# Sharing the high-part weight rounding of the steady per-head turns between GpSimd and ScalarE

A Trainium2 kernel in raw Bass, reviewed for correctness before it was run.

## The reference

~~~python
import math
import jax, jax.numpy as jnp
from jax import lax
import numpy as np
D_MODEL = 1024
BATCH = 1
SEQ = 512
DEPTH = 1
N_HEADS_A = D_MODEL // 128
HEAD_DIM_A = 64
A_QK_WIDTH = N_HEADS_A * 2 * HEAD_DIM_A
A_V_WIDTH = N_HEADS_A * 2 * HEAD_DIM_A
N_HEADS_B = D_MODEL // 128
DK_B = 128
DV_B = 128
B_QK_WIDTH = N_HEADS_B * DK_B
B_V_WIDTH = N_HEADS_B * DV_B
CONV_B = 4
CHUNK_B = 64
N_BRANCH = 2
D_FF = ((8 * D_MODEL // 3 + 127) // 128) * 128
CONV_FF = 3
D_PLE = 256
N_BUCKETS = 32
MAX_DISTANCE = 128
Q_BLOCK = 128
EPS = 1e-6
NEG_INF = -1e30
SPLITS = (A_QK_WIDTH, A_QK_WIDTH, A_V_WIDTH, B_QK_WIDTH, B_QK_WIDTH, B_V_WIDTH, B_V_WIDTH, N_HEADS_B, N_HEADS_B, N_BRANCH * D_MODEL)
D_IN = sum(SPLITS)
kernel_name = "hybrid_diffattn_gdn_convffn_block"
def rmsnorm(x, g):
    xf = x.astype(jnp.float32)
    y = xf * lax.rsqrt(jnp.mean(xf * xf, axis=-1, keepdims=True) + EPS)
    return (y * g.astype(jnp.float32)).astype(x.dtype)
def l2norm(x):
    xf = x.astype(jnp.float32)
    return xf * lax.rsqrt(jnp.sum(xf * xf, axis=-1, keepdims=True) + EPS)
def causal_dwconv(x, w):
    K = w.shape[0]
    S = x.shape[1]
    xp = jnp.pad(x, ((0, 0), (K - 1, 0), (0, 0)))
    y = xp[:, 0:S] * w[0]
    for j in range(1, K):
        y = y + xp[:, j:j + S] * w[j]
    return y
def rel_bucket(rel):
    n = jnp.maximum(rel, 0)
    max_exact = N_BUCKETS // 2
    nf = jnp.maximum(n, 1).astype(jnp.float32)
    large = max_exact + (jnp.log(nf / max_exact) / math.log(MAX_DISTANCE / max_exact) * (N_BUCKETS - max_exact)).astype(jnp.int32)
    large = jnp.minimum(large, N_BUCKETS - 1)
    return jnp.where(n < max_exact, n, large)
def diff_attention(q, k, v, lam, bias_table):
    B, S, H, _, d = q.shape
    nb = S // Q_BLOCK
    qb = q.reshape(B, nb, Q_BLOCK, H, 2, d).transpose(1, 0, 2, 3, 4, 5)
    k_pos = jnp.arange(S)
    def block(args):
        idx, q_blk = args
        q_pos = idx * Q_BLOCK + jnp.arange(Q_BLOCK)
        rel = q_pos[:, None] - k_pos[None, :]
        bias = bias_table[rel_bucket(rel)].astype(jnp.float32).transpose(2, 0, 1)
        logits = jnp.einsum('bqhjd,bkhjd->bhjqk', q_blk, k, preferred_element_type=jnp.float32)
        logits = logits + bias[None, :, None]
        logits = jnp.where((rel >= 0)[None, None, None], logits, NEG_INF)
        probs = jax.nn.softmax(logits, axis=-1)
        w = probs[:, :, 0] - lam * probs[:, :, 1]
        return jnp.einsum('bhqk,bkhe->bqhe', w.astype(v.dtype), v)
    out = lax.map(block, (jnp.arange(nb), qb))
    return out.transpose(1, 0, 2, 3, 4).reshape(B, S, H, 2 * d)
def gated_delta_rule(q, k, v, g, beta):
    B, S, H, dk = q.shape
    dv = v.shape[-1]
    C = CHUNK_B
    N = S // C
    def to_chunks(t):
        return t.reshape(B, N, C, H, t.shape[-1]).transpose(1, 0, 3, 2, 4)
    q, k, v = to_chunks(q), to_chunks(k), to_chunks(v)
    g = jnp.cumsum(g.reshape(B, N, C, H).transpose(1, 0, 3, 2), axis=-1)
    beta = beta.reshape(B, N, C, H).transpose(1, 0, 3, 2)
    tril = jnp.tril(jnp.ones((C, C), dtype=bool))
    strict = jnp.tril(jnp.ones((C, C), dtype=bool), -1)
    decay = jnp.exp(jnp.where(tril, g[..., :, None] - g[..., None, :], -jnp.inf))
    k_beta = k * beta[..., None]
    v_beta = v * beta[..., None]
    kkT = jnp.einsum('nbhid,nbhjd->nbhij', k_beta, k)
    A = jnp.eye(C, dtype=jnp.float32) + jnp.where(strict, kkT * decay, 0.0)
    rhs = jnp.concatenate([v_beta, k_beta * jnp.exp(g)[..., None]], axis=-1)
    sol = lax.linalg.triangular_solve(A, rhs, left_side=True, lower=True, unit_diagonal=True)
    u = sol[..., :dv]
    w = sol[..., dv:]
    attn_intra = jnp.where(tril, jnp.einsum('nbhid,nbhjd->nbhij', q, k) * decay, 0.0)
    def step(state, inp):
        q_c, k_c, u_c, w_c, g_c, a_c = inp
        v_new = u_c - w_c @ state
        o = (q_c * jnp.exp(g_c)[..., None]) @ state + a_c @ v_new
        g_last = g_c[..., -1]
        k_dec = k_c * jnp.exp(g_last[..., None] - g_c)[..., None]
        state = state * jnp.exp(g_last)[..., None, None] + jnp.swapaxes(k_dec, -1, -2) @ v_new
        return state, o
    s0 = jnp.zeros((B, H, dk, dv), dtype=jnp.float32)
    _, o = lax.scan(step, s0, (q, k, u, w, g, attn_intra))
    return o.transpose(1, 0, 3, 2, 4).reshape(B, S, H, dv)
def setup_inputs(seed: int = 0) -> dict:
    key = jax.random.key(seed)
    ks = jax.random.split(key, 26)
    f32 = jnp.float32
    nrm = lambda k, shape, s: jax.random.normal(k, shape, f32) * s
    gain = lambda k, shape: 1.0 + 0.02 * jax.random.normal(k, shape, f32)
    dt = jnp.exp(jax.random.uniform(ks[10], (DEPTH, N_HEADS_B), f32, math.log(1e-3), math.log(1e-1)))
    return {
        "x": nrm(ks[0], (BATCH, SEQ, D_MODEL), 1.0),
        "p": nrm(ks[1], (DEPTH, BATCH, SEQ, D_PLE), 1.0),
        "w_in": nrm(ks[2], (DEPTH, D_MODEL, D_IN), D_MODEL ** -0.5),
        "attn_norm": gain(ks[3], (DEPTH, D_MODEL)),
        "qnorm_a": gain(ks[4], (DEPTH, HEAD_DIM_A)),
        "knorm_a": gain(ks[5], (DEPTH, HEAD_DIM_A)),
        "lam_a": nrm(ks[6], (DEPTH, 4, HEAD_DIM_A), 0.1),
        "subln_a": gain(ks[7], (DEPTH, 2 * HEAD_DIM_A)),
        "rel_bias": nrm(ks[8], (N_BUCKETS, N_HEADS_A), 0.3),
        "conv_b": nrm(ks[9], (DEPTH, CONV_B, 2 * B_QK_WIDTH + B_V_WIDTH), CONV_B ** -0.5),
        "a_log_b": jnp.log(jax.random.uniform(ks[11], (DEPTH, N_HEADS_B), f32, 1.0, 16.0)),
        "dt_bias_b": dt + jnp.log(-jnp.expm1(-dt)),
        "onorm_b": gain(ks[12], (DEPTH, DV_B)),
        "w_br_a": nrm(ks[13], (DEPTH, A_V_WIDTH, D_MODEL), A_V_WIDTH ** -0.5),
        "w_br_b": nrm(ks[14], (DEPTH, B_V_WIDTH, D_MODEL), B_V_WIDTH ** -0.5),
        "w_out": nrm(ks[15], (DEPTH, D_MODEL, D_MODEL), D_MODEL ** -0.5),
        "ffn_norm": gain(ks[16], (DEPTH, D_MODEL)),
        "w_up": nrm(ks[17], (DEPTH, D_MODEL, 2 * D_FF), D_MODEL ** -0.5),
        "conv_ff": nrm(ks[18], (DEPTH, CONV_FF, 2 * D_FF), CONV_FF ** -0.5),
        "conv_ff_bias": nrm(ks[19], (DEPTH, 2 * D_FF), 0.01),
        "w_down": nrm(ks[20], (DEPTH, D_FF, D_MODEL), D_FF ** -0.5),
        "ple_norm": gain(ks[21], (DEPTH, D_MODEL)),
        "w_ple_gate": nrm(ks[22], (DEPTH, D_MODEL, D_MODEL), D_MODEL ** -0.5),
        "w_ple_proj": nrm(ks[23], (DEPTH, D_PLE, D_MODEL), D_PLE ** -0.5),
    }
def reference(x, p, w_in, attn_norm, qnorm_a, knorm_a, lam_a, subln_a, rel_bias, conv_b, a_log_b, dt_bias_b, onorm_b, w_br_a, w_br_b, w_out, ffn_norm, w_up, conv_ff, conv_ff_bias, w_down, ple_norm, w_ple_gate, w_ple_proj):
    Bsz, S, _ = x.shape
    cuts = np.cumsum(SPLITS)[:-1].tolist()
    for i in range(DEPTH):
        lam_init = 0.8 - 0.6 * math.exp(-0.3 * i)
        h = rmsnorm(x, attn_norm[i])
        proj = h @ w_in[i]
        qa, ka, va, qb, kb, vb, zb, bb, ab, gl = jnp.split(proj, cuts, axis=-1)
        qa = rmsnorm(qa.reshape(Bsz, S, N_HEADS_A, 2, HEAD_DIM_A), qnorm_a[i]) * (HEAD_DIM_A ** -0.5)
        ka = rmsnorm(ka.reshape(Bsz, S, N_HEADS_A, 2, HEAD_DIM_A), knorm_a[i])
        lq = lam_a[i].astype(jnp.float32)
        lam = jnp.exp(jnp.sum(lq[0] * lq[1])) - jnp.exp(jnp.sum(lq[2] * lq[3])) + lam_init
        oa = diff_attention(qa, ka, va.reshape(Bsz, S, N_HEADS_A, 2 * HEAD_DIM_A), lam, rel_bias)
        oa = (rmsnorm(oa, subln_a[i]) * (1.0 - lam_init)).reshape(Bsz, S, A_V_WIDTH)
        qkv = jax.nn.silu(causal_dwconv(jnp.concatenate([qb, kb, vb], axis=-1), conv_b[i]))
        qb, kb, vb = jnp.split(qkv, [B_QK_WIDTH, 2 * B_QK_WIDTH], axis=-1)
        qb = l2norm(qb.reshape(Bsz, S, N_HEADS_B, DK_B)) * (DK_B ** -0.5)
        kb = l2norm(kb.reshape(Bsz, S, N_HEADS_B, DK_B))
        vb = vb.reshape(Bsz, S, N_HEADS_B, DV_B).astype(jnp.float32)
        beta = jax.nn.sigmoid(bb.astype(jnp.float32))
        g = -jnp.exp(a_log_b[i].astype(jnp.float32)) * jax.nn.softplus(ab.astype(jnp.float32) + dt_bias_b[i].astype(jnp.float32))
        ob = gated_delta_rule(qb, kb, vb, g, beta).astype(x.dtype)
        ob = (rmsnorm(ob, onorm_b[i]) * jax.nn.silu(zb.reshape(Bsz, S, N_HEADS_B, DV_B))).reshape(Bsz, S, B_V_WIDTH)
        gates = jax.nn.sigmoid(gl.reshape(Bsz, S, N_BRANCH, D_MODEL))
        mixed = gates[:, :, 0] * (oa @ w_br_a[i]) + gates[:, :, 1] * (ob @ w_br_b[i])
        x = x + mixed @ w_out[i]
        h = rmsnorm(x, ffn_norm[i])
        u = causal_dwconv(h @ w_up[i], conv_ff[i]) + conv_ff_bias[i]
        ug, uv = jnp.split(u, 2, axis=-1)
        x = x + (jax.nn.silu(ug) * uv) @ w_down[i]
        h = rmsnorm(x, ple_norm[i])
        x = x + jax.nn.sigmoid(h @ w_ple_gate[i]) * (p[i] @ w_ple_proj[i])
    return x
_drawn_inputs = setup_inputs
def setup_inputs(seed=0):
    import zlib
    import numpy as np
    out = dict(_drawn_inputs(seed))
    spreads = {}
    factors = {'attn_norm': 3.555,
     'qnorm_a': 7.974,
     'knorm_a': 6.906,
     'subln_a': 52.531,
     'onorm_b': 42.52,
     'ffn_norm': 12.279,
     'conv_ff_bias': 24.311,
     'ple_norm': 200.0,
     'rel_bias': 4.738,
     'p': 8.0,
     'w_ple_gate': 8.0,
     'w_ple_proj': 8.0}
    for name, (base, spread) in spreads.items():
        noise = np.random.default_rng([zlib.crc32(name.encode()), seed]).standard_normal(out[name].shape)
        drawn = base * np.exp(spread * noise) if base else spread * noise
        out[name] = __import__('jax').numpy.asarray(drawn.astype(out[name].dtype))
    for name, factor in factors.items():
        out[name] = (out[name] * factor).astype(out[name].dtype)
    return out
~~~

## The kernel before

This version passed the check below.

Parts that the change does not touch are left out, as marked.

~~~python
import math
from contextlib import ExitStack
import numpy as np
import concourse.bass as bass
from concourse import mybir
F32 = mybir.dt.float32
F32R = mybir.dt.float32r
ALU = mybir.AluOpType
ACT = mybir.ActivationFunctionType
AX_X = mybir.AxisListType.X
P = 128
T = 512
NT = T // P
D = 1024
KD = D // P
H = 8
HEAD = 64
SUB = 32
ROWS = 4 * H
STEPS = ((2, 3, 1, 8, 1, 8, 1, 9), ((1, 1), (1, 1, 1), (1, 1, 1), (1, 1, 1)))
STEPS_FIRST = ((2, 4, 1, 9, 1, 8, 1, 8), ((1, 1), (1, 1, 1), (1, 1, 1), (1, 1, 1)))
STEPS_LATE = ((2, 3, 1, 7, 1, 8, 1, 8), ((0, 0), (1, 1, 1), (1, 1, 1), (1, 1, 1)))
STEPS_LAST = ((2, 3, 2, 7, 1, 5, 1, 3), ((1, 1), (2, 2, 2), (2, 2, 2), (2, 2, 2)))
FF = 2816
KF = FF // P
PLE = 256
KP = PLE // P
PIECE = 2
EPS = 1e-6
NEG = -1e30
LAM_INIT = 0.8 - 0.6 * math.exp(0.0)
COLS = {"qa": 0, "ka": D, "va": 2 * D, "qb": 3 * D, "kb": 4 * D, "vb": 5 * D, "zb": 6 * D,
        "ba": 7 * D, "g0": 7 * D + 16, "g1": 8 * D + 16}
C_ID, C_FLIP, C_CUM, C_HALF, C_ONES, C_MASK, C_HOT = 0, 1, 2, 3, 4, 5, 6
CONST_COLS = C_HOT * P + 384
LINE = 384
PA_ATTN, PA_FFN, PA_PLE, PA_CONV, PA_QN, PA_KN, PA_SUB, PA_ON = 0, 8, 16, 24, 120, 121, 122, 123
PA_TAP = (128, 128 + 44, 256)
PA_FBIAS = 256 + 44
# ... lines 40 to 81 left out
FIRST = ("qa", "ka", "va")
TURN = ("qb", "vb", "qa", "ka", "va", "zb")
LATE = ("qb", "vb", "zb")
KEY_BANKS = (5, 6, 7)
HEAD_BANKS = (1, 0, 2)
AHEAD = {"qa": 2, "ka": 2, "va": 2, "qb": 1, "vb": 1, "zb": 1}
class Stream:
    def __init__(self):
        self.count, self.slot, self.bank = 0, {}, {3: 1}
        self.ba = Segment(self, 1, [0], [0])
        def heads(n):
            k = self.count - 1
            return Segment(self, 1, [(self.count + i) % 4 for i in range(n)], [HEAD_BANKS[(k + i) % 3] for i in range(n)])
        self.keys = heads(H)
        self.first = heads(len(FIRST))
        self.lead = heads(len(TURN))
        self.heads = [heads(len(TURN)) for _ in range(H - 2)]
        self.late = heads(len(LATE))
        slots, four = [(self.count + i) % 4 for i in range(4)], [0, 1, 2, 3]
        self.mix_a = Segment(self, KD // 2, slots, [2, 1, 3, 0])
# ... lines 102 to 111 left out
FFN_PARTS = (8, 8, 6)
FFN_FIRST = (0, 8, 16)
FFN_ORDER = (("up", 0), ("up", 1), ("down", 0), ("up", 2), ("down", 1), ("down", 2))
FFN_HALF = (0, 1, 0)
def build(nc, x, p, w_in, attn_norm, qnorm_a, knorm_a, lam_a, subln_a, rel_bias, conv_b, a_log_b,
# ... lines 117 to 120 left out
    with ctx:
        def sb(name, shape, dt=F32, stack=ctx):
            return stack.enter_context(nc.sbuf_tensor(name, shape, dt))
        sems = {}
        def sem(name):
            if name not in sems:
                sems[name] = ctx.enter_context(nc.semaphore(name))
# ... lines 128 to 140 left out
        LOW, UP = slice(0, HEAD), slice(HEAD, P)
# ... lines 142 to 235 left out
        bank = [ctx.enter_context(nc.psum_tensor(f"bank{b}", [P, T], F32)) for b in range(8)]
# ... lines 237 to 243 left out
        dram_rows = nc.dram_tensor("cum_rows_out", (NT * H, P), F32, kind="Internal").ap()
        dram_line = nc.dram_tensor("bias_line", (H, LINE), F32, kind="Internal").ap()
# ... lines 246 to 277 left out
        IN_BANKS = (3, 4, 5, 1, 2, 7)
        @block.sync
        def _(sp):
            def load(c, w, col0, k=KD, row0=0):
                if not isinstance(c.number, int):
                    split = sp.to_reg(c.number - 3)
                    sp.wait_ge(sem("consts_in"), 16)
                    sp.wait_ge(low_ready, split)
                elif c.number > 3:
                    sp.wait_ge(low_ready, c.number - 3)
# ... lines 288 to 326 left out
            key_rows(1)
            for n in range(5, H):
                load(stream.keys.at(n), w_in0, COLS["kb"] + n * P)
                key_rows(n - 3)
            for n, name in enumerate(FIRST):
                load(stream.first.at(n), w_in0, COLS[name])
                key_rows(n + 5)
            for n, name in enumerate(TURN):
                load(stream.lead.at(n), w_in0, COLS[name] + (AHEAD[name] - 1) * P)
                if n == 0:
                    rows_of(0)
            for h in range(H - 2):
                for n, name in enumerate(TURN):
                    if n == 2:
                        rows_of(h + 1)
                    load(stream.heads[h].at(n), w_in0, h * P + (COLS[name] + AHEAD[name] * P))
            for n, name in enumerate(LATE):
                if n == 1:
                    rows_of(H - 1)
                load(stream.late.at(n), w_in0, COLS[name] + (H - 2 + AHEAD[name]) * P)
            for seg, gate, branch in ((stream.mix_a, COLS["g0"], bra0), (stream.mix_b, COLS["g1"], brb0)):
                with sp.Fori(0, KD // 2) as n:
                    for q in range(2):
                        load(seg.at(q, n), w_in0, n * (2 * P) + (gate + q * P))
                    for q in range(2):
                        load(seg.at(2 + q, n), branch, n * (2 * P) + q * P)
            sp.wait_ge(sem("ob_done"), H + 1)
            for t in range(NT):
                sp.dma_start(x_back[:, t, :], x[0, t * P:(t + 1) * P, :]).then_inc(sem("x_back_in"), 16)
            with sp.Fori(0, KD // 4) as n:
                for q in range(4):
                    load(stream.out.at(q, n), wout0, n * (4 * P) + q * P)
            for name, part in FFN_ORDER:
                if name == "up":
                    with sp.Fori(0, FFN_PARTS[part] // 2) as n:
                        for q in range(4):
                            first = (FFN_FIRST[part] + q // 2) * P + (q % 2) * FF
                            load(stream.up[part].at(q, n), w_up0, n * (2 * P) + first)
                    if part == 0:
                        sp.wait_ge(product_ready, stream.up[0].first)
                        sp.dma_start(p_tok[:, :, :], p[0, 0].rearrange("(t q) c -> q t c", q=P)).then_inc(sem("p_in"), 16)
                else:
                    with sp.Fori(0, KD // 4) as n:
                        for q in range(4):
                            load(stream.down[part].at(q, n), w_down0, n * (4 * P) + q * P,
                                 FFN_PARTS[part], FFN_FIRST[part] * P)
            with sp.Fori(0, KD // 2) as n:
                for q in range(4):
                    c = stream.ple.at(q, n)
                    if q % 2 == 0:
                        load(c, gate0, n * (2 * P) + (q // 2) * P)
                    else:
                        load(c, proj0, n * (2 * P) + (q // 2) * P, KP)
            with sp.Fori(0, KD - 1) as n:
                sp.wait_ge(sem("y_ready"), n + 1)
                sp.dma_start(out[0, :, bass.ds(n * P, P)].rearrange("(t p) c -> p t c", p=P),
                             y_tok[:, :, bass.ds(n * P, P)]).then_inc(sem("stored"), 16)
            for half_ in range(2):
                ts = slice(2 * half_, 2 * half_ + 2)
                sp.wait_ge(sem("y_ready"), KD + half_)
                sp.dma_start(out[0, half_ * T // 2:(half_ + 1) * T // 2, (KD - 1) * P:D].rearrange("(t p) c -> p t c", p=P),
                             y_tok[:, ts, (KD - 1) * P:D]).then_inc(sem("stored"), 16)
            sp.wait_ge(sem("stored"), 16 * (KD + 1))
        @block.gpsimd
        def _(pool):
            def split(c, k=KD):
                pool.wait_ge(high_ready, c.number + 1)
                for k0 in range(0, k, PIECE):
                    ks = slice(k0, min(k0 + PIECE, k))
                    ins = pool.tensor_tensor(wlo[c.slot][:, ks, :], raw[c.slot][:, ks, :],
                                             whi[c.slot][:, ks, :].bitcast(F32), ALU.subtract)
                ins.then_inc(low_ready, 1)
            def both(c):
                if isinstance(c.number, int):
                    come, multiplied = c.arrival * 16, c.number - 3
                else:
                    come, multiplied = pool.to_reg(c.arrival * 16), pool.to_reg(c.number - 3)
                    pool.wait_ge(sem("consts_in"), 16)
                pool.wait_ge(arrived[c.slot], come)
                if not isinstance(multiplied, int) or multiplied > 0:
                    pool.wait_ge(product_ready, multiplied)
                pool.tensor_copy(whi[c.slot][:, :, :], raw[c.slot][:, :, :]).then_inc(high_ready, 1)
                split(c)
            pool.memset(o_a[:, 1:H + 1, :], 0.0).then_inc(sem("xf_set"), 1)
            for c in [stream.ba.at(0)] + [stream.keys.at(n) for n in range(H)]:
                both(c)
            for c in [stream.first.at(n) for n in range(len(FIRST))] + [stream.lead.at(n) for n in range(len(TURN))]:
                both(c)
            for h in range(H - 2):
                for n in range(len(TURN)):
                    both(stream.heads[h].at(n))
                    if h == 0 and n == 0:
                        pool.wait_ge(sem("turned_back"), 2)
                        pool.wait_ge(low_ready, stream.heads[0].at(0).number + 1)
                        for b in range(2):
                            pool.tensor_copy(xf[strip(b), :, strip(b)], li[strip(b), :, :]).then_inc(sem("xf_set"), 1)
                            pool.wait_ge(sem("xf_set"), b + 2)
            for n in range(len(LATE)):
                both(stream.late.at(n))
            for n in range(13):
                both(stream.mix_a.at(n))
            for n in range(13, 16):
                split(stream.mix_a.at(n))
            segments = [(stream.mix_b, [KD] * 4), (stream.out, [KD] * 4)]
            for name, part in FFN_ORDER:
                if name == "up":
                    segments.append((stream.up[part], [KD] * 4))
                else:
                    segments.append((stream.down[part], [FFN_PARTS[part]] * 4))
            segments.append((stream.ple, [KD, KP] * 2))
            for seg, ks in segments:
                with pool.Fori(0, seg.turns) as n:
                    for q in range(4):
                        split(seg.at(q, n), ks[q])
        @block.tensor
        def _(pe):
            for name in ("a_turned", "a_scores"):
                pe.sem_inc(sem(name), 1)
            def gemm(c, x_hi, x_lo, k=KD, x0=0, more=None, ready=None):
                pe.wait_ge(low_ready, c.number + 1)
                if not isinstance(c.uses, int) or c.uses > 0:
                    pe.wait_ge(bank_free[c.bank], c.uses)
                acc = bank[c.bank][:, :]
                for i in range(k):
                    if ready is not None:
                        pe.wait_ge(sem(ready[0]), ready[1] + i + 1)
                    for n, (w, xx) in enumerate(((whi, x_hi), (whi, x_lo), (wlo, x_hi))):
                        last = i == k - 1 and n == 2
                        mm = pe.matmul(acc, w[c.slot][:, i, :], xx[:, x0 + i, :],
                                       start=(i == 0 and n == 0), stop=last)
                    if i < k - 1:
                        yield
                if more is not None:
                    mm = more(acc)
                mm.then_inc(product_ready, 1)
                yield
            def run(*gens):
                for g in gens:
                    for _ in g:
                        pass
            class Fill:
                def __init__(self, *gens):
                    self.gens = list(gens)
                def step(self, n=1):
                    for _ in range(n):
                        while self.gens:
                            try:
                                next(self.gens[0])
                                break
                            except StopIteration:
                                self.gens.pop(0)
                def rest(self):
                    while self.gens:
                        self.step()
            pe.wait_ge(sem("consts_in"), 16)
            for t in range(NT):
                if t == NT - 1:
                    pe.wait_ge(sem("params_in"), 16 * 13)
                    pe.transpose(bank[0][:, 0:124], prow[0:124, 0, :], ident[0:124, 0:124])
                    pe.transpose(bank[0][:, P:P + 88], prow[0:88, 1, :], ident[0:88, 0:88])
                    pe.transpose(bank[0][:, 2 * P:2 * P + 88], prow[0:88, 2, :],
                                 ident[0:88, 0:88]).then_inc(sem("params_T"), 1)
                pe.wait_ge(sem("x_normed"), t + 1)
                for c in range(len(IN_BANKS)):
                    mm = pe.transpose(bank[IN_BANKS[c]][:, t * P:(t + 1) * P], x_tok[:, t, c * P:(c + 1) * P], ident)
                    if t == NT - 1:
                        mm.then_inc(sem("x_T"), 1)
            pe.wait_ge(sem("lines_in"), 16 * 2)
            pe.wait_ge(sem("eps_set"), 4)
            pe.matmul(bank[6][0:H, 0:LINE], tab[:, :], hot[:, :], start=True, stop=True).then_inc(sem("line_mm"), 1)
            for c in range(len(IN_BANKS), KD):
                pe.wait_ge(sem("h_split"), c - len(IN_BANKS) + 1)
                for t in range(NT):
                    mm = pe.transpose(bank[IN_BANKS[c % len(IN_BANKS)]][:, t * P:(t + 1) * P], x_tok[:, t, c * P:(c + 1) * P], ident)
                mm.then_inc(sem("x_T"), 1)
            run(gemm(stream.ba.at(0), hn_hi, hn_lo, ready=("h_split", 0)))
            f = Fill(*[gemm(stream.keys.at(n), hn_hi, hn_lo) for n in range(H)],
                     *[gemm(stream.first.at(n), hn_hi, hn_lo) for n in range(len(FIRST))])
            f.step(2)
            pe.wait_ge(sem("ba_gates"), 1)
            for t in range(NT):
# ... lines 508 to 615 left out
            HALF = ROWS // 2
# ... lines 617 to 687 left out
            def turn(h, at, fill, attention=True, more_a=True, steps=STEPS):
# ... lines 689 to 705 left out
                mm.then_inc(sem("qk"), 1)
                if h > 0 and not halves_ob(h - 1):
                    ob_sum(h - 1)
                f.step(before[1] - 2 if h == 0 else before[1])
                if h > 0 and halves_ob(h - 1):
                    ob_sum(h - 1)
                if h == 0:
# ... lines 713 to 759 left out
                for t in range(NT):
# ... lines 761 to 769 left out
                    pe.wait_ge(sem("vnew"), h * NT + (t + 1))
                    if t == 0 and h > 0:
                        pe.wait_ge(sem("ob_sum_read"), h)
                    if t < NT - 1:
                        pe.matmul(bank[5][:, 0:P], kdec[:, t, :], us[:, t, :], start=True, stop=True).then_inc(sem("kv"), 1)
                    if t == 0 and attention:
                        pe.wait_ge(sem("k_copied"), a + 1)
                    mm = pe.matmul(bank[6][:, ts], us[:, t, :], at_[:, t, :], start=(t == 0), stop=True, skip_group_check=True)
                    if t == NT - 1:
                        mm.then_inc(sem("ob_mm"), 1)
                    f.step(scan[t][1])
                    if t == 0 and attention:
                        attend(a)
                    if attention and t == (1 if halves_oa(a) else 2):
                        attention_sum(a)
                    if t == 2 and more_a:
                        qk_sum(h + 2, 1, at("ka"))
                if attention:
# ... lines 788 to 794 left out
            for h in range(H - 2):
                turn(h, place(stream.heads[h], TURN), fill_of(stream.heads[h], TURN), steps=STEPS if h > 0 else STEPS_FIRST)
            turn(H - 2, place(stream.late, LATE), fill_of(stream.late, LATE) + [gemm(stream.mix_a.at(q, 0), hn_hi, hn_lo) for q in range(2)],
                 more_a=False, steps=STEPS_LATE)
# ... lines 799 to 882 left out
        def _(act):
# ... lines 884 to 891 left out
            def rsqrt(dst, src, scale, name, value):
                link(nc.scalar.activation(dst, src, ACT.Ln, bias=sm[:, 28:29], scale=scale))
                done(nc.scalar.activation(dst, dst, ACT.Exp, scale=-0.5), name, value)
            def high(c):
                act.wait_ge(arrived[c.slot], c.arrival * 16)
                if not isinstance(c.number, int) or c.number > 3:
# ... lines 898 to 986 left out
            def silu_exp(h, n):
                s = silu[h % 2 if n == 1 else 0][:, :]
                wait(act, *stage("b_conv", h, n))
                if n == 1 and h > 1:
                    act.wait_ge(sem("k_silu"), h - 1)
                if n == 0:
# ... lines 993 to 1044 left out
                if h > 1:
                    act.wait_ge(sem("lower"), h - 1)
                for t in range(NT):
                    ins = nc.scalar.activation(decs[h % 2][:, t, :], crows[h % 2][:, t, :], ACT.Relu,
                                               bias=gates[:, G_CUM, t, h:h + 1], scale=-1.0)
                done(ins, "key_rows_read", h + 1)
                done(nc.scalar.activation(decs[h % 2][:, :, :], decs[h % 2][:, :, :], ACT.Exp, scale=-1.0), "key_dec", h + 1)
            def diagonals(h):
                m = slice(h * NT, (h + 1) * NT)
                act.wait_ge(sem("lower"), h + 1)
                nc.scalar.activation(dd[strip(1), m, 0:SUB], dd[strip(1), m, SUB:2 * SUB], ACT.Copy)
                done(nc.scalar.activation(dd[strip(3), m, 0:SUB], dd[strip(3), m, SUB:2 * SUB], ACT.Copy), "diagonals", h + 1)
            def place_rows():
                act.wait_ge(sem("xf_set"), 1)
                act.wait_ge(sem("turned_back"), 1)
                for b in (1, 0):
                    done(nc.scalar.activation(xf[strip(b), :, HEAD + SUB * b:HEAD + SUB * (b + 1)], dd[strip(b), :, 0:SUB], ACT.Copy),
                         "placed", 2 - b)
            def pair_sign(g):
                b, m = (5, 7)[g], slice(g * ROWS // 2, (g + 1) * ROWS // 2)
                act.wait_ge(sem("inverse_x"), g + 1)
                nc.scalar.activation(xf[strip(0), m, SUB:2 * SUB], groups(b, SUB)[strip(0), :, :], ACT.Copy, scale=-1.0)
                done(nc.scalar.activation(xf[strip(2), m, 3 * SUB:P], groups(b, SUB)[strip(2), :, :], ACT.Copy, scale=-1.0),
                     "placed", 3 + g)
            def place_columns():
                act.wait_ge(sem("turned_back"), 2)
                for b in (2, 3):
                    done(nc.scalar.activation(xf[strip(b), :, strip(b)], li[strip(b), :, :], ACT.Copy), "placed", b + 3)
            def half_take(g):
                b = (5, 7)[g % 2]
                act.wait_ge(sem("inverse_x"), g + 3)
                done(nc.scalar.activation(xf[LOW, 8 * g:8 * g + 8, UP], groups(b, HEAD)[LOW, :, :], ACT.Copy, scale=-1.0),
                     "xf_ready", g + 1)
            def first_decay():
                act.wait_ge(sem("rows_in"), 16)
                for t in range(NT):
                    ins = nc.scalar.activation(dec[:, t, :], crow[:, t, :], ACT.Relu,
                                               bias=gates[:, G_CUM, t, 0:1], scale=-1.0)
                done(ins, "rows_read", 1)
                done(nc.scalar.activation(dec[:, :, :], dec[:, :, :], ACT.Exp, scale=-1.0), "dec", 1)
            def attention_square(h):
                act.wait_ge(sem("a_out"), h + 1)
                done(nc.scalar.activation(pr[1][:, :], bank[3][:, :], ACT.Square), "oa_sq", h + 1)
                if halves_oa(h):
                    done(nc.scalar.activation(o_high[:, :], pr[1][:, :], ACT.Copy), "o_sq_high", count_oa(h))
            def attention_root(h):
                act.wait_ge(sem("oa_sum"), h + 1)
                rsqrt(pr[1][:, :], bank[4][:, :], 1.0 / P, "oa_r", h + 1)
            def pair_copy(g):
                b = (5, 7)[g]
                act.wait_ge(sem("inverse_u"), g + 1)
                m = slice(g * ROWS // 2, (g + 1) * ROWS // 2)
                nc.scalar.activation(dd[strip(1), m, 0:SUB], groups(b, SUB)[strip(1), :, :], ACT.Copy)
                done(nc.scalar.activation(dd[strip(3), m, 0:SUB], groups(b, SUB)[strip(3), :, :], ACT.Copy), "inverse_ui", g + 1)
            def half_copy(g):
                b = (5, 7)[g % 2]
                act.wait_ge(sem("inverse_u"), g + 3)
                done(nc.scalar.activation(lt6[UP, 8 * g:8 * g + 8, :], groups(b, HEAD)[UP, :, :], ACT.Copy), "inverse_ui", g + 3)
            def lead_turn(at):
                softmax(0, 0)
                keep_w(0, 0)
                first_tap(0, 0, at("qb"))
                softmax(0, 1)
                keep_w(0, 1)
                first_tap(0, 2, at("vb"))
                head_exps(0)
                softmax(0, 2)
                silu_exp(0, 0)
                keep_w(0, 2)
                k_copy(0)
                prep_qk(1, 0, at("qa"))
                softmax(0, 3)
                silu_exp(0, 2)
                keep_w(0, 3)
                v_copy(0)
                prep_r(1, 0, at("qa"))
                first_decay()
                attention_square(0)
                prep_qk(1, 1, at("ka"))
                square_q(0)
                attention_root(0)
                prep_r(1, 1, at("ka"))
                prep_v(1, at("va"))
                place_rows()
            def high_a(chunks):
                for k in chunks:
                    act.wait_ge(sem("oa_done"), k + 2)
                    done(nc.scalar.activation(oa_hi[:, k, :], o_a[:, k, :], ACT.Copy), "o_high", k + 1)
            def turn(h, at, gate_at, attention=True, more_a=True):
                a = h + 1
                if not attention:
                    high_a(range(H - 1, H))
                if attention:
                    softmax(a, 0)
                if h > 0:
                    ob_r(h - 1)
                if h == 0:
                    pair_copy(0)
                    pair_copy(1)
                if attention:
                    keep_w(a, 0)
                gate_z(h, gate_at("zb"))
                if attention:
                    first_tap(a, 0, at("qb"))
                    softmax(a, 1)
                    if h == 0:
                        pair_sign(0)
                        pair_sign(1)
                    keep_w(a, 1)
                    if h == 0:
                        place_columns()
                    silu_exp(a, 0)
                    if h < H // 2:
                        half_copy(h)
                    softmax(a, 2)
                    first_tap(a, 2, at("vb"))
                    head_exps(a)
                    keep_w(a, 2)
                    if h < H // 2:
                        half_take(h)
                    k_copy(a)
                    if more_a:
                        prep_qk(h + 2, 0, at("qa"))
                    square_q(a)
                    softmax(a, 3)
                    silu_exp(a, 2)
                    keep_w(a, 3)
                    v_copy(a)
                    if more_a:
                        prep_r(h + 2, 0, at("qa"))
                    if not more_a:
                        high_a(range(2))
                    attention_square(a)
                    if more_a:
                        prep_qk(h + 2, 1, at("ka"))
                    decay_exp(a)
                    if not more_a:
                        high_a(range(2, 4))
                    attention_root(a)
                    if not more_a:
                        high_a(range(4, H - 1))
                else:
                    gate_a(0)
                    gate_a(1)
                if more_a:
                    prep_r(h + 2, 1, at("ka"))
                act.wait_ge(sem("ob_mm"), h + 1)
                if h > 0:
                    act.wait_ge(sem("ob_done"), h + 1)
                done(nc.scalar.activation(sqo[:, :], bank[6][:, :], ACT.Square), "ob_sq", h + 1)
                if more_a:
                    prep_v(h + 2, at("va"))
                if halves_ob(h):
                    ob_high(h)
                if not attention:
                    gate_a(2)
                    gate_a(3)
            def gate_a(n):
                c, g = stream.mix_a.at(n % 2, n // 2), sqr[n % 2][:, :]
                act.wait_ge(product_ready, c.number + 1)
                if n >= 2:
                    act.wait_ge(sem("ga_used"), n - 1)
                done(nc.scalar.activation(g, bank[c.bank][:, :], ACT.Exp, scale=-1.0), bank_free[c.bank], c.uses + 1)
                link(nc.scalar.activation(g, g, ACT.Ln, bias=sm[:, 29:30]))
                done(nc.scalar.activation(g, g, ACT.Exp, scale=-1.0), "ga_made", n + 1)
            def place(seg, names, h=0):
                return lambda name: seg.at(names.index(name), h)
            first_tap(0, 1, stream.keys.at(0))
            for h in range(H):
                if h == 1:
                    act.wait_ge(sem("g_cum"), 1)
                    link(nc.scalar.activation(plane(G_EXP), plane(G_CUM), ACT.Exp))
                    act.wait_ge(sem("g_cum"), 2)
                    link(nc.scalar.activation(plane(G_KD), plane(G_T), ACT.Exp))
                silu_exp(h, 1)
                if h < H - 1:
                    first_tap(h + 1, 1, stream.keys.at(h + 1))
                if h > 1:
                    diagonals(h - 2)
                for k in ((), (0, 1))[h] if h < 2 else (h,):
                    key_decay(k)
            prep_qk(0, 0, stream.first.at(0))
            diagonals(H - 2)
            diagonals(H - 1)
            prep_r(0, 0, stream.first.at(0))
            prep_qk(0, 1, stream.first.at(1))
            key_norms()
            prep_r(0, 1, stream.first.at(1))
            prep_v(0, stream.first.at(2))
            places = [place(stream.lead, TURN)] + [place(stream.heads[h], TURN) for h in range(H - 2)] + [place(stream.late, LATE)]
            lead_turn(places[0])
            for h in range(H - 2):
                turn(h, places[h + 1], places[h])
            turn(H - 2, places[H - 1], places[H - 2], more_a=False)
            turn(H - 1, None, places[H - 1], attention=False, more_a=False)
            ob_r(H - 1)
            def mix(seg, n, made, used, ahead, own=2):
                for q in range(2):
                    c = seg.at(q, n)
                    act.wait_ge(product_ready, c.number + 1)
                    act.wait_ge(sem(used), n * 2 + (q - 1 + ahead))
                    done(nc.scalar.activation(sg[q][:, :], bank[c.bank][:, :], ACT.Sigmoid), bank_free[c.bank], c.uses + 1)
                    act.sem_inc(sem(made), 1)
                    if q < own:
                        high(seg.at(q + 3, n))
                if own == 0:
                    act.wait_ge(low_ready, seg.at(5, n).number)
                for q in range(2, 4):
                    high(seg.at(q + 3, n))
            act.wait_ge(sem("ga_used"), 4)
            mix(stream.mix_a, 2, "ga_made", "ga_used", 0, own=0)
            act.wait_ge(sem("ob_done"), H + 1)
            for k in range(H):
                done(nc.scalar.activation(ob_hi[:, k, :], o_b[:, k, :], ACT.Copy), "o_high", H + k + 1)
            with act.Fori(3, KD // 2) as n:
                mix(stream.mix_a, n, "ga_made", "ga_used", 0)
            act.wait_ge(sem("ga_used"), KD)
            with act.Fori(0, KD // 2) as n:
                mix(stream.mix_b, n, "gb_made", "gb_used", 2)
            def split_x1(stage, n, gain):
                act.wait_ge(sem("x1_ready"), stage * KD + n + 1)
                done(nc.scalar.activation(hn_hi[:, n, :], x1[:, n, :], ACT.Copy, scale=pt[:, gain + n:gain + n + 1]),
                     "n_high", stage * KD + n + 1)
                if n >= 2:
                    act.wait_ge(sem("n_acc"), stage * (KD - 1) + max(n - 2, 1))
                s = (sqn, (s0, tn))[stage][n % 2]
                done(nc.scalar.activation(s[:, :], x1[:, n, :], ACT.Square), "n_sq", stage * KD + n + 1)
            for n in range(KD):
                split_x1(0, n, PA_FFN)
                high(stream.out.at(n + 3))
            def norm_r(stage):
                act.preload_act_table_set("natural_log_exp_and_others")
                act.wait_ge(sem("n_acc"), (stage + 1) * (KD - 1))
                done(nc.scalar.activation(fa_hi[:, 8, :], rs[:, :], ACT.Copy), "n_rs_high", stage + 1)
                act.wait_ge(sem("n_sum"), stage + 1)
                rsqrt(rs[:, :], bank[4][:, :], 1.0 / D, "n_r", stage + 1)
            norm_r(0)
            act.preload_act_table_set("sigmoid_and_others")
            for name, part in FFN_ORDER:
                if name == "up":
                    seg = stream.up[part]
                    for pair in range(FFN_PARTS[part]):
                        f = FFN_FIRST[part] + pair
                        for q, u, v in ((0, u0, vr0), (1, u1, vr1)):
                            high(seg.at(2 * pair + q + 3))
                            act.wait_ge(sem("vr_ready"), 2 * f + q + 1)
                            done(nc.scalar.activation(u[:, :], v[:, :], ACT.Identity, bias=col(PA_FBIAS + q * KF, f),
# ... lines 1292 to 1301 left out
                elif part < 2:
                    with act.Fori(0, stream.down[part].turns) as n:
                        for q in range(4):
                            high(stream.down[part].at(q + 3, n))
                else:
                    for n in range(KD):
                        high(stream.down[part].at(n + 3))
                        split_x1(1, n, PA_PLE)
            norm_r(1)
            act.preload_act_table_set("sigmoid_and_others")
            def ple_turn(n, ahead):
                for q in range(4):
                    if q < ahead:
                        high(stream.ple.at(q + 3, n))
                    if q % 2 == 0:
                        k = n * 2 + q // 2
# ... lines 1318 to 1323 left out
        def _(dve):
# ... lines 1325 to 1347 left out
            V = nc.vector
# ... lines 1349 to 1566 left out
            def turn(h, at, attention=True, more_a=True):
                a = h + 1
                if attention:
                    maxima(a, 0)
                if h > 0 and halves_ob(h - 1):
                    low_ob(h - 1)
                dve.wait_ge(sem("qk"), h + 1)
# ... lines 1574 to 1649 left out
                done(V.scalar_tensor_tensor(out=sqo[:, :], in0=sqb[h % 2][:, :], scalar=EPS * P * P, in1=sqo[:, :],
                                            op0=ALU.mult, op1=ALU.add), "ob_mixed", h + 1)
                if attention and not more_a:
                    low_a(range(NT - 1, 5))
            def finish_z(h):
# ... lines 1655 to 1684 left out
            LINKS = {}
            lead_turn(place(stream.lead, TURN))
            for h in range(H - 2):
                turn(h, place(stream.heads[h], TURN))
            turn(H - 2, place(stream.late, LATE), more_a=False)
            turn(H - 1, None, attention=False, more_a=False)
# ... lines 1691 to 1807 left out
            def gated(n, q):
# ... lines 1809 to 1812 left out
                dve.sem_inc(sem("gate_scaled"), 1)
                last = isinstance(k, int) and k == KD - 1
                if not last and not (isinstance(k, int) and k == 0):
                    turned_y(k - 1)
                y = yT[q % 2]
# ... lines 1818 to 1844 left out
_INS = ["x", "p", "w_in", "attn_norm", "qnorm_a", "knorm_a", "lam_a", "subln_a", "rel_bias", "conv_b",
        "a_log_b", "dt_bias_b", "onorm_b", "w_br_a", "w_br_b", "w_out", "ffn_norm", "w_up", "conv_ff",
        "conv_ff_bias", "w_down", "ple_norm", "w_ple_gate", "w_ple_proj"]
def kernel(**inputs):
# ... lines 1849 to 1853 left out
    args = [nc.dram_tensor(n, a.shape, mybir.dt.from_np(a.dtype), kind="ExternalInput").ap()
            for n, a in arrays.items()]
    args.append(nc.dram_tensor("out_0", (1, T, D), F32, kind="ExternalOutput").ap())
# ... lines 1857 to 1860 left out
~~~

## The change

Each streamed weight chunk is split into a rounded high part and a low remainder, and until now GpSimd made both parts for every per-head chunk. For `stream.heads[1]` to `stream.heads[5]`, the first three chunks of a turn (`qb`, `vb`, `qa`) now have their high part made on ScalarE, one turn ahead, while GpSimd does only the subtraction. The ScalarE copies sit directly after the reads of the products that free the corresponding slots, so they should rarely wait and should take load off GpSimd.

~~~diff
--- before.py
+++ after.py
@@ -413,9 +413,12 @@
             for c in [stream.first.at(n) for n in range(len(FIRST))] + [stream.lead.at(n) for n in range(len(TURN))]:
                 both(c)
             for h in range(H - 2):
                 for n in range(len(TURN)):
-                    both(stream.heads[h].at(n))
+                    if h > 0 and n < 3:
+                        split(stream.heads[h].at(n))
+                    else:
+                        both(stream.heads[h].at(n))
                     if h == 0 and n == 0:
                         pool.wait_ge(sem("turned_back"), 2)
                         pool.wait_ge(low_ready, stream.heads[0].at(0).number + 1)
                         for b in range(2):
@@ -1131,8 +1134,11 @@
                     act.wait_ge(sem("oa_done"), k + 2)
                     done(nc.scalar.activation(oa_hi[:, k, :], o_a[:, k, :], ACT.Copy), "o_high", k + 1)
             def turn(h, at, gate_at, attention=True, more_a=True):
                 a = h + 1
+                def high_next(n):
+                    if 0 <= h < H - 3:
+                        high(stream.heads[h + 1].at(n))
                 if not attention:
                     high_a(range(H - 1, H))
                 if attention:
                     softmax(a, 0)
@@ -1164,8 +1170,9 @@
                         half_take(h)
                     k_copy(a)
                     if more_a:
                         prep_qk(h + 2, 0, at("qa"))
+                        high_next(0)
                     square_q(a)
                     softmax(a, 3)
                     silu_exp(a, 2)
                     keep_w(a, 3)
@@ -1176,8 +1183,9 @@
                         high_a(range(2))
                     attention_square(a)
                     if more_a:
                         prep_qk(h + 2, 1, at("ka"))
+                        high_next(1)
                     decay_exp(a)
                     if not more_a:
                         high_a(range(2, 4))
                     attention_root(a)
@@ -1193,8 +1201,9 @@
                     act.wait_ge(sem("ob_done"), h + 1)
                 done(nc.scalar.activation(sqo[:, :], bank[6][:, :], ACT.Square), "ob_sq", h + 1)
                 if more_a:
                     prep_v(h + 2, at("va"))
+                    high_next(2)
                 if halves_ob(h):
                     ob_high(h)
                 if not attention:
                     gate_a(2)
~~~

## The check

The check is the build for the chip, then a run in the instruction-level simulator with its race detector on. The run must end, and the outputs must be finite and agree with the reference within bounds. The ways it can end:

A. it passes
B. a data race: two accesses to the same memory (SBUF, PSUM or DRAM) that nothing orders, a PSUM bank conflict among them
C. a semaphore race: a wait that different increments can meet, or an increment or clear that is not ordered with a wait and can change what the wait sees
D. deadlock or hang: instructions wait on each other for ever, whether the build finds the cycle, the simulator stops, or the run times out
E. NaN or inf turns up in an output or on the way
F. wrong values: finite, but they differ from the reference by more than the check allows
G. a read of memory that was never written or still holds another tile's data, or an access out of bounds
H. the build refuses the kernel: no space, an operand or instruction that the hardware rules do not allow, or a check of the builder such as low-precision accumulation
I. the chip stops the program with an error

## The review, before the run

**Coverage.** Pool takes the `split` path for `h > 0 and n < 3`, which is `heads[1..5]`, chunks 0 to 2. ScalarE's guard `0 <= h < H - 3` gives h = 0..4 and calls `high(stream.heads[h + 1].at(n))` for n = 0, 1, 2. The two sets match, so the total count on `high_ready` is unchanged.

**Numbering.** ba is 0, keys are 1–8, first is 9–11, lead is 12–17, `heads[0]` is 18–23 and `heads[1]` is 24–29. Chunk 24 uses slot 0, after chunk 20.

**Slot reuse.** `high` waits for arrival and then, from its visible guard `c.number > 3` and the matching code in `both`, for `product_ready >= c.number - 3`. For chunk 24 that is 21, so chunk 20 has been multiplied. `prep_qk(h + 2, 0, at("qa"))` just before it consumes that same product. Chunks 25 and 26 pair with `ka` and `va` in the same way. `whi` and `raw` are safe for the slot itself.

**Deadlock.** The load of chunk 24 needs `low_ready >= 21`, which is already true once chunk 20 has been multiplied. The load of chunk 26 sits behind `rows_of(h + 2)` on the sync queue. ScalarE passes `decay_exp(a)`, which waits for the row buffer's reader, before `high_next(2)`, so that reader is not behind that wait. Pool's `split` of 24–26 waits on ScalarE work of turn h, and that work needs only chunks up to 23. No cycle found.

**Numerics.** A ScalarE Copy into `whi` is already used for the later segments, and Copy needs no table-set switch. This is safe.

**Back to Pool.** Before `both(heads[1].at(3))`, Pool has passed `split(heads[1].at(2))`, which waits `high_ready >= 27`. Pool's increment for chunk 27 is therefore ordered after ScalarE's three.

**Pool to ScalarE: least trusted.** `high_ready` is one counter, and `split` reads it as "chunks 0..c.number are rounded" (`pool.wait_ge(high_ready, c.number + 1)`). That holds only if the increments come in chunk order. Chunks 21, 22 and 23 are still incremented by Pool's `both`, and chunk 24 by ScalarE.

By the waits of `high` itself, ScalarE's increment for 24 needs only the arrival of 24 and the product of 20. The load of 24 needs only the split of 20. None of these implies that Pool has copied 21, 22 or 23.

Concrete case: `high_ready` is 23 and Pool has issued the `tensor_copy` of chunk 23. ScalarE finishes chunk 24 and raises the counter to 24. Pool's `split(23)` waits for 24 and can be released by ScalarE's increment, before its own copy of `whi[3]` has completed. Different increments can meet one wait, and the read of `whi` behind it loses its ordering. The same pattern returns at 30, 36, 42 and 48.

An indirect order through TensorE does not help. `attend(a)` follows about 35 fill steps, while `zb` (the sixth 8-step gemm) starts only after step 40. `high_next(0)` comes even before `softmax(a, 3)`. ScalarE has therefore seen nothing that depends on chunk 23's low part.

The older code treats exactly this handover with care. Before ScalarE first takes over in `mix_a`, it does `act.wait_ge(low_ready, seg.at(5, n).number)`, which is chunk 13 of that segment, the first one Pool only splits. That wait puts all of Pool's earlier increments first. `high_next` has no counterpart, and the presence of the older wait suggests that `high` does not contain one.

The race detector should report the unordered increments of `high_ready` against Pool's wait, around chunks 21–24. A report on `whi` as a data race is the second possibility.

A 0.08, B 0.06, C 0.81, D 0.03, E 0.003, F 0.01, G 0.004, H 0.002, I 0.001

Forecast: C

## The result

The version failed with a semaphore race.

~~~text
SemaphoreRace: Activation (I-6722) increments semaphore 104:w_high from 24 to 25 and is not ordered after Pool (I-880)'s wait for it >= 23, which can be met by Pool (I-878) (incremented it to 23) and also by this update: on hardware the wait may pass after either.
~~~

## The repair

A later version passed the same check. Against the failing version:

~~~diff
--- before.py
+++ after.py
@@ -1131,19 +1131,21 @@
                 place_rows()
             def high_a(chunks):
                 for k in chunks:
                     act.wait_ge(sem("oa_done"), k + 2)
                     done(nc.scalar.activation(oa_hi[:, k, :], o_a[:, k, :], ACT.Copy), "o_high", k + 1)
             def turn(h, at, gate_at, attention=True, more_a=True):
                 a = h + 1
                 def high_next(n):
                     if 0 <= h < H - 3:
-                        high(stream.heads[h + 1].at(n))
+                        c = stream.heads[h + 1].at(n)
+                        act.wait_ge(low_ready, c.number)
+                        high(c)
                 if not attention:
                     high_a(range(H - 1, H))
                 if attention:
                     softmax(a, 0)
                 if h > 0:
                     ob_r(h - 1)
                 if h == 0:
                     pair_copy(0)
                     pair_copy(1)
~~~

## Why

`high_ready` is one counter that two engines raise, and with the change they take turns at it. Pool's `split` reads it as a statement about one chunk: `pool.wait_ge(high_ready, c.number + 1)`. That reading holds only while the increments arrive in chunk order.

The numbers fit the message, with `w_high` taken to be `high_ready` (the line that names it is left out). Chunk 0 is `ba`, 1–8 are the keys, 9–11 `first`, 12–17 `lead`, 18–23 `heads[0]` and 24–26 the first three of `heads[1]`. Pool's wait for 23 is therefore the one in `split` for chunk 22, `heads[0].at(4)`. The increment that took the counter to 23 is Pool's own `tensor_copy(...).then_inc(high_ready, 1)` for that chunk. Every earlier chunk goes through Pool's `both`. The Activation increment from 24 to 25 is then the first one ScalarE makes: chunk 24, `high_next(0)` in the turn with `h == 0`.

By the visible guards, ScalarE's work on chunk 24 depends on the arrival of 24 and on products up to chunk 20. The load of 24 waits for `low_ready` 21, which is the split of chunk 20. Nothing shown makes it follow Pool's wait for chunk 22. If Pool is late, the counter can stand at 22 (chunks 0–21), ScalarE can add one for chunk 24, and Pool's wait for 23 passes before its own copy of chunk 22 has been counted.

In the failing run this did not occur. The counter already stood at 24 when ScalarE raised it. Pool issues its copy of chunk 23 only after its wait for 23, so that wait had already been met by Pool's own increment. The detector reports the missing order.

The repair adds `act.wait_ge(low_ready, c.number)` before `high(c)`. In the code shown, only Pool's `split` raises `low_ready`. For chunk 24 the value 24 means that Pool has finished the splits of 0–23 and so has passed every earlier wait on `high_ready`. ScalarE's increment can no longer meet any of them. This cures the cause: it supplies the missing order and makes the counter a true chunk count again. It is the same kind of handover wait that `mix` already carried as `act.wait_ge(low_ready, seg.at(5, n).number)`.

Naming `c` is only a convenience. The wait for `n == 0` covers the handover reported. For `n` of 1 and 2 the increments follow earlier ScalarE increments, as they do in later segments without such a wait, so those two waits may be unnecessary. That is not run. The way back to Pool needed no change, since Pool's copy of chunk 27 follows its own wait for 27.

The evidence does not settle why the wait for 23 was named rather than the wait for 22 or 24. The wait for 22 may be ordered through lines left out. Later turns were not reached as reports.

## On a chip

By the code, Pool's wait could pass early on a chip if ScalarE rounds chunk 24 while Pool is still behind on chunk 22, and the tool says the same of hardware. Whether values would then go wrong is not shown: the released `split` reads what Pool's own previous `tensor_copy` wrote in the same partitions, and the Trainium skill's GPSIMD Engine Reference reports stale reads between consecutive Pool instructions only for partitions that a different core wrote.

## The review in hindsight

The deciding step was to read `pool.wait_ge(high_ready, c.number + 1)` as a claim about chunk order. The review then asked whether ScalarE's increment for 24 implied Pool's copies of 21, 22 and 23. Comparing with the older wait in `mix` pointed to what was absent.

The worked case took `split(23)` and its wait for 24, while the tool named the wait for 23, which is chunk 22. The case still holds: Pool reaches the wait for 24 after the wait for 23, so an increment that is not ordered after the earlier wait is not ordered after the later one. Two points were weaker. The review also said that the read of `whi` "loses its ordering" without asking whether Pool's own order on the same partitions still protects it. The count of "about 35 fill steps" leaned on schedule code that is left out, so it cannot be recounted from the print.

## What to carry to other kernels

When a second engine begins to increment a counter that waits read as "items 0..n are done", check that its first increment is ordered after every earlier increment that those waits count, not only that the totals match. Guards that protect the data slot, such as arrival and the product of four chunks before, need not order the counter. Look at how the same code hands the counter over elsewhere: a wait on the consumer's progress there is a reason to ask, at each new handover, what supplies the same order.
